# A change to a kernel

A Trainium2 kernel in Tile. Each change is traced through the code before it is run; then its result is given, and at the end why.

## The inputs

From the reference program:

~~~python
D_MODEL = 1024
BATCH = 1
SEQ = 256
DEPTH = 2
GRID_W = 64
Q_BLOCK = 128
HEAD_DIM = 64
ROPE_THETA = 10000.0
EPS = 1e-6
NEG_INF = -1e30
A_HEADS = 8
A_KV_HEADS = 2
B_HEADS = 8
B_BRANCHES = ((128, 1), (512, 4), (2048, 16))
NUM_BUCKETS = 32
REL_MAX_DISTANCE = 1024
C_HEADS = 16
C_Q_RANK = 256
C_KV_RANK = 128
C_NOPE_DIM = 64
C_ROPE_DIM = 32
C_V_DIM = 64
D_FF = 4 * D_MODEL
A_Q_W = A_HEADS * HEAD_DIM
A_KV_W = A_KV_HEADS * HEAD_DIM
B_W = B_HEADS * HEAD_DIM
AB_IN_W = A_Q_W + 2 * A_KV_W + 3 * B_W
AB_OUT_IN = A_Q_W + B_W
C_DOWN_W = C_Q_RANK + C_KV_RANK + C_ROPE_DIM
C_QK_DIM = C_NOPE_DIM + C_ROPE_DIM
C_OUT_IN = C_HEADS * C_V_DIM
N_EVEN = (DEPTH + 1) // 2
N_ODD = DEPTH // 2
N_EVEN_2 = (DEPTH + 1) // 2
N_ODD_2 = DEPTH // 2
MIX_WIDTH = D_MODEL
HALF = MIX_WIDTH // 2
ML_HEADS = 4
ML_HD = HALF // ML_HEADS
ML_CHUNK = 64
FOX_HEADS = 8
FOX_HD = HALF // FOX_HEADS
FOX_QBLOCK = 128
SSM_HEADDIM = 64
SSM_HEADS = HALF // SSM_HEADDIM
SSM_GROUPS = 2
SSM_CONV = 4
def setup_inputs(seed=0):
    out = dict(first_inputs(seed))
    for name, value in second_inputs(seed + 1).items():
        if name != "x":
            out[name + "_2"] = value
    return out
def setup_inputs(seed=0):
    import zlib
    import numpy as np
    out = dict(_drawn_inputs(seed))
    spreads = {}
    factors = {'norm_mix_g': 7.033,
     'a_q_norm_g': 8.0,
     'a_k_norm_g': 8.0,
     'c_q_norm_g': 8.0,
     'c_kv_norm_g': 8.0,
     'ev_ml_norm_2': 8.0,
     'od_conv_b_2': 8.0,
     'od_d_skip_2': 8.0,
     'od_ssm_norm_2': 8.0,
     'od_pool_b_2': 8.0,
     'od_pool_scale_2': 3.003,
     'ffn_conv_b_2': 6.512}
    for name, (base, spread) in spreads.items():
        noise = np.random.default_rng([zlib.crc32(name.encode()), seed]).standard_normal(out[name].shape)
        drawn = base * np.exp(spread * noise) if base else spread * noise
        out[name] = __import__('jax').numpy.asarray(drawn.astype(out[name].dtype))
    for name, factor in factors.items():
        out[name] = (out[name] * factor).astype(out[name].dtype)
    return out
~~~

## The kernel

This version passes the check below. Parts that the changes do not touch are left out, as marked.

~~~python
import math
from contextlib import ExitStack
import numpy as np
import concourse.bass as bass
import concourse.tile as tile
from concourse import mybir
from concourse._compat import with_exitstack
F32 = mybir.dt.float32
F32R = mybir.dt.float32r
AF = mybir.ActivationFunctionType
ALU = mybir.AluOpType
AX = mybir.AxisListType
P = 128
S = 256
D = 1024
KT = D // P
# ... lines 17 to 19 left out
RAWS = 3
# ... lines 21 to 25 left out
    return np.concatenate([np.arange(a, b) for a, b in spans])
def _mla_q_cols(pair):
    out = []
    for h in (2 * pair, 2 * pair + 1):
# ... lines 30 to 33 left out
        rope = [x1, x2, x2, x1]
        out += [nope, *rope] if h % 2 == 0 else [*rope, nope]
    return np.concatenate(out)
def weight_plan():
    plan = []
    def xs(name, idx, cols, kts=range(KT), nk=4):
# ... lines 40 to 56 left out
    def ffn(idx):
        cc = lambda t: _cols((128 * t, 128 * t + 128), (N_FF2 + 128 * t, N_FF2 + 128 * t + 128))
        xs("ffn_w_up_2", idx, np.concatenate([cc(0), cc(1)]))
        for i in range(1, 11):
            ws("ffn_w_up_2", idx, cc(2 * i))
            ws("ffn_w_up_2", idx, cc(2 * i + 1))
            if i >= 2:
                down("ffn_w_down_2", idx, [2 * (i - 2), 2 * (i - 2) + 1])
        for d in (9, 10):
            down("ffn_w_down_2", idx, [2 * d, 2 * d + 1])
# ... lines 67 to 100 left out
def lay_weights(inputs):
    parts, sizes = [], []
    src = {}
# ... lines 104 to 115 left out
    for name, idx, kts, cols in weight_plan():
        if "|" in name:
# ... lines 118 to 120 left out
            b = np.concatenate([block("c_w_uq", 0, [0, 1], qc), block("c_w_ukv", 0, [0], kn)], axis=1)
# ... lines 122 to 124 left out
        sizes.append(b.shape[1])
    return np.concatenate(parts), sizes
def shape_tables():
    f = np.float32
    t = {}
    def angles(pos, dim):
        inv = f(10000.0) ** (-np.arange(0, dim, 2, dtype=f) / f(dim))
        return pos.astype(f)[:, None] * inv[None, :].astype(f)
    def tok(a):
        return a.reshape(2, P, -1).transpose(1, 0, 2).reshape(P, -1).astype(f)
    row, col = np.repeat(np.arange(4), 64), np.tile(np.arange(64), 4)
    ang = np.concatenate([angles(row, 32), angles(col, 32)], axis=-1)
    c, s = np.cos(ang).astype(f), np.sin(ang).astype(f)
    t["rope_ax"] = np.concatenate([tok(np.concatenate([c, c], 1)), tok(np.concatenate([-s, s], 1))], axis=1)
    ang = angles(np.arange(S), 32)
    c, s = np.cos(ang).astype(f), np.sin(ang).astype(f)
    t["rope_k"] = np.concatenate([tok(np.concatenate([c, c], 1)), tok(np.concatenate([-s, s], 1))], axis=1)
    sc = f(96.0 ** -0.5)
    rope = np.concatenate([c.T, c.T, -s.T, s.T], 0) * sc
    ones = np.full((64, S), sc, f)
    t["rope_q"] = np.concatenate([np.concatenate([ones, rope], 0), np.concatenate([rope, ones], 0)], axis=1).astype(f)
    off = np.arange(-255, 256)
    n = np.abs(off)
    nf = np.maximum(n, 1).astype(f)
# ... lines 149 to 161 stand in the diff
    t["mask_s"] = np.concatenate([np.where(i[:, None] <= i[None, :], 0, NEG).astype(f), z], 1)
    pw = np.zeros((4, S, S), f)
    tt = np.arange(S)
    for g, w in enumerate((2, 4, 8, 16)):
        for a in range(S):
# ... lines 167 to 171 left out
    t["ident"] = np.eye(P, dtype=f)
    return {k: np.ascontiguousarray(v, dtype=f) for k, v in t.items()}
class Kern:
    def __init__(self, ctx, tc, a, sizes, stop=None):
# ... lines 176 to 178 left out
        self.wraw = pool("wraw", RAWS)
# ... lines 180 to 182 left out
        self.scrp = pool("scr", 1)
        self.gb = pool("gb", 2)
        self.tn = pool("tn", 24)
        psum = bass.MemoryType.PSUM
# ... lines 187 to 189 left out
        self.dram = pool("dram", 1, space=bass.MemoryType.DRAM)
        self.bg, self.bgcost, self.marks, self.deferred = [], 0.0, set(), []
        self.sizes = sizes
        self.off = np.concatenate([[0], np.cumsum([P * n for n in sizes])]).tolist()
        self.raw, self.w = {}, {}
        self.n_dma = self.n_split = self.n_free = 0
        self.freed = set()
        self.blocks = {}
        for i, (name, idx, *_) in enumerate(weight_plan()):
# ... lines 199 to 202 left out
    def ps(self, shape, kind="s"):
        pool = {"acc": self.p_acc, "s": self.p_s, "o": self.p_o}[kind]
        return pool.tile(shape, F32, tag=kind, name=kind)
    def scr(self, shape):
        return self.scrp.tile(shape, F32, tag="s4", name="s4", bufs=3)
    def scr2(self, shape):
        return self.scrp.tile(shape, F32, tag="s2", name="s2", bufs=5)
    def tiny(self, n):
        return self.tn.tile([P, n], F32, tag="tiny", name="tiny")
# ... lines 212 to 219 stand in the diff
                out=t[:, :n], in_=self.a["weights"][self.off[i]:self.off[i + 1]].rearrange("(p n) -> p n", p=P)
            )
            self.raw[i] = t
            self.n_dma += 1
    def split_step(self):
        i = self.n_split
        n = self.sizes[i]
# ... lines 227 to 231 left out
        raw = self.raw[i]
        a, b = self.part, min(self.part + SUB, n)
        self.nc.scalar.activation(out=hi[:, a:b], in_=raw[:, a:b], func=AF.Copy)
        self.nc.vector.tensor_tensor(out=lo[:, a:b], in0=raw[:, a:b], in1=hi[:, a:b].bitcast(F32), op=ALU.subtract)
        self.part = b
        if b == n:
            del self.raw[i]
            self.part = 0
            self.n_split += 1
            self.dmas()
    def can_split(self):
        return self.n_split < min(self.n_free + RING, len(self.sizes))
    def piece(self, name, nk):
        i = self.blocks[name].pop(0)
        while self.n_split <= i:
            assert self.can_split(), (name, i, self.n_free)
            self.split_step()
        n = self.sizes[i]
# ... lines 250 to 254 left out
        while self.n_free in self.freed:
# ... lines 256 to 282 left out
    def defer(self, ns, fn):
        self.deferred.append([ns, fn])
    def flush(self):
        while self.deferred:
            self.deferred.pop(0)[1]()
    def wait(self, mark):
        while mark not in self.marks:
            yield None
    def need(self, *marks):
        for mark in marks:
            while mark not in self.marks:
# ... lines 294 to 297 left out
    def mm(self, out, lhsT, rhs, start=True, stop=True):
        self.nc.tensor.matmul(out, lhsT=lhsT, rhs=rhs, start=start, stop=stop)
    def tr(self, out, in_):
        self.nc.tensor.transpose(out, in_, self.ident)
    def mm3x(self, out, xh, xl, wh, wl, start, stop):
        self.mm(out, xh, wh, start, False)
        self.mm(out, xh, wl, False, False)
        self.mm(out, xl, wh, False, stop)
    def mm3w(self, out, xh, xl, wh, wl, start, stop):
        self.mm(out, wh, xh, start, False)
        self.mm(out, wh, xl, False, False)
        self.mm(out, wl, xh, False, stop)
    def split_from(self, hi, lo, src):
        self.nc.scalar.activation(out=hi, in_=src, func=AF.Copy)
        self.nc.vector.tensor_tensor(out=lo, in0=src, in1=hi.bitcast(F32), op=ALU.subtract)
    def xt_tile(self):
        t = self.xp.tile([P, 2, KT, S], F32R, tag="xt", name="xt")
        return t
    def unit_x(self, w, xt, ncols, npieces, post, mid=None, kind="acc"):
# ... lines 317 to 324 stand in the diff
                    pieces.append(self.piece(w, nk))
# ... lines 326 to 331 stand in the diff
                if h == 1:
                    self.free(pieces[j])
            post(h, acc)
    def unit_w(self, w, xt, post, kind="acc", nkt=KT):
        pc = self.piece(w, nkt)
        _, wh, wl = pc
        acc = self.ps([P, 2, S], kind)
        for j in range(2):
            for kt in range(nkt):
                self.mm3w(acc[:, j], xt[:, 0, kt], xt[:, 1, kt], wh[:, kt, j * P:j * P + P],
                          wl[:, kt, j * P:j * P + P], kt == 0, kt == nkt - 1)
                self.tick(3 * 109)
        self.free(pc)
        post(acc)
    def down_piece(self, acc, pc, x, h, start, stop, cs=(0, 1)):
        _, wh, wl = pc
# ... lines 348 to 354 left out
    def down_last(self, acc, pcs, xs, post, mid, start=False):
        n = len(pcs)
        for h in range(2):
            for c in range(2):
                for i in range(n):
                    if h == 1 and c == 1 and i == n - 1:
                        mid()
                    self.down_piece(acc, pcs[i], xs[i], h, start and i == 0, i == n - 1, (c,))
                post(h, c, acc[h][c])
# ... lines 364 to 383 stand in the diff
        return g
    def rms_part(self, h, g, dst):
        nc, res = self.nc, self.res
        ss = self.tiny(2)
        junk = self.scr2([P, 512])
        for c in range(2):
            nc.scalar.activation(out=junk, in_=res[:, h, c * 512:c * 512 + 512], func=AF.Square,
                                 accum_out=ss[:, c:c + 1])
        tot = self.tiny(1)
        nc.vector.tensor_tensor(out=tot, in0=ss[:, 0:1], in1=ss[:, 1:2], op=ALU.add)
        rs = self.rstd(tot, 1.0 / D, 0)
        for c in range(2):
            sl = slice(c * 512, c * 512 + 512)
            nc.vector.scalar_tensor_tensor(out=dst[:, sl], in0=res[:, h, sl], scalar=rs, in1=g[:, sl],
                                           op0=ALU.mult, op1=ALU.mult)
    def ln_part(self, h, g, b, st):
        nc, res = self.nc, self.res
        mv = self.tiny(2)
        nc.vector.bn_aggr(out=mv, in_=st)
        rs = self.rstd(mv[:, 1:2], 1.0, 1)
        for c in range(2):
            sl = slice(c * 512, c * 512 + 512)
            nc.vector.scalar_tensor_tensor(out=res[:, h, sl], in0=res[:, h, sl], scalar=mv[:, 0:1], in1=g[:, sl],
                                           op0=ALU.subtract, op1=ALU.mult)
            nc.vector.scalar_tensor_tensor(out=res[:, h, sl], in0=res[:, h, sl], scalar=rs, in1=b[:, sl],
                                           op0=ALU.mult, op1=ALU.add)
    def tr_half(self, src, xt, h, cs=(0, 1)):
        for c in cs:
            p = self.ps([P, 4, P])
            for k in range(4):
                kt = 4 * c + k
                self.tr(p[:, k], src[:, kt * P:kt * P + P])
            t = slice(h * P, h * P + P)
            self.split_from(xt[:, 0, 4 * c:4 * c + 4, t], xt[:, 1, 4 * c:4 * c + 4, t], p)
    def ffn(self, xt, part_b, gated, layer, post, mid):
        up_w, down_w = [((n + "_2") if gated else n, layer) for n in (("ffn_w_up", "ffn_w_down") if gated else ("mlp_w1", "mlp_w2"))]
        nc = self.nc
        hT = self.xp.tile([P, 4, 2, 2, S], F32R, tag="xt", name="hT")
        if gated:
            cw = self.lay.tile([P, 22, 2, 4], F32, tag="cw", name="cw")
            nc.sync.dma_start(out=cw, in_=self.a["ffn_conv"][layer].rearrange("p (t g f) -> p t g f", t=22, g=2))
            nu = 22
        else:
            nu = 16
        def up_mlp(u, p):
            r = self.lay.tile([P, 512], F32, tag="r", name="r", bufs=2)
# ... lines 430 to 450 left out
        up = up_ffn if gated else up_mlp
        slot = (lambda u: u // 2) if gated else (lambda u: u)
# ... lines 453 to 459 left out
        self.unit_x(up_w, xt, 512, 2, post0, part_b, kind="s")
# ... lines 461 to 490 left out
    def exp_rows(self, p, src, nb, hh, n, scale=1.0):
# ... lines 492 to 496 left out
    def attend(self, npairs, prep, logits, v, out, name, add=None, causal=False):
# ... lines 498 to 500 left out
        def stage_s(i, h):
            n = P if causal and h == 0 else S
            ps = self.ps([P, 2, S])
# ... lines 504 to 512 left out
            else:
                for j in range(2):
                    nb = self.tiny(1)
                    nc.vector.tensor_tensor_reduce(out=pr[:, j, :n], in0=ps[:, j, :n], in1=add(i, h, j), scale=-1.0,
                                                   scalar=3e38, op0=ALU.add, op1=ALU.min, accum_out=nb)
                    self.exp_rows(pr[:, j, :n], pr[:, j, :n], nb, j, n, scale=-1.0)
        def stage_t(i, h):
            if h == 0:
                pt[i] = self.scr([P, 2, 2, S])
            nk = 1 if causal and h == 0 else 2
            pr = pm.pop((i, h))
            ps = self.ps([P, 2, 2, P])
            for j in range(2):
                for k in range(nk):
                    self.tr(ps[:, j, k], pr[:, j, k * P:k * P + P])
            yield 2 * nk * 109
            dst = pt[i][:, :, 0:nk, h * P:h * P + P]
            if h == 0:
                nc.scalar.activation(out=dst, in_=ps[:, :, 0:nk], func=AF.Copy)
            else:
                nc.vector.tensor_copy(out=dst, in_=ps[:, :, 0:nk])
        def stage_o(i):
            t = pt.pop(i)
            o = self.ps([P, S], "o")
            if causal:
                for j in range(2):
                    self.mm(o, v(i, j, 0), t[:, j, 0], j == 0, False)
                for j in range(2):
                    self.mm(o[:, P:], v(i, j, 1), t[:, j, 1, P:], False, j == 1)
                yield 6 * 216
            else:
                for j in range(2):
                    for k in range(2):
                        self.mm(o, v(i, j, k), t[:, j, k], j + k == 0, j + k == 2)
                yield 4 * 432
# ... lines 548 to 565 stand in the diff
        src = [None, None]
        box = {}
        def post(h, c, acc):
            sl = slice(c * 512, c * 512 + 512)
            nc.vector.tensor_tensor(out=self.res[:, h, sl], in0=acc, in1=self.res[:, h, sl], op=ALU.add)
            if c == 1:
                src[h] = self.res[:, h] if in_place else self.scr([P, D])
                self.rms_part(h, g, src[h])
        def mid():
            box["xt"] = self.xt_tile()
            self.tr_half(src[0], box["xt"], 0)
        def part_b():
            self.tr_half(src[1], box["xt"], 1)
        return post, mid, part_b, box
    def close_ln(self, which, layer, last=False):
        nc = self.nc
        g = self.gain(f"{which}_g_2", layer * D)
        b = self.gain(f"{which}_b_2", layer * D)
        box = {}
        st = [self.tiny(12), self.tiny(12)]
        def post(h, c, acc):
            sl = slice(c * 512, c * 512 + 512)
            nc.vector.scalar_tensor_tensor(out=self.res[:, h, sl], in0=self.res[:, h, sl], scalar=ALPHA, in1=acc,
                                           op0=ALU.mult, op1=ALU.add)
            nc.vector.bn_stats(out=st[h][:, 6 * c:6 * c + 6], in_=self.res[:, h, sl])
            if c == 1:
                self.ln_part(h, g, b, st[h])
                if last:
                    nc.sync.dma_start(out=self.a["out"][h * P:h * P + P, :], in_=self.res[:, h])
        def mid():
            if not last:
                box["xt"] = self.xt_tile()
                self.tr_half(self.res[:, 0], box["xt"], 0)
        def part_b():
            self.tr_half(self.res[:, 1], box["xt"], 1)
        return post, mid, part_b, box
    def project(self, w, oT, order, needs, close):
        post, mid, part_b, box = close
        acc = [[self.ps([P, 512], "acc") for _ in range(2)] for _ in range(2)]
        x = lambda d: (lambda k: (oT[:, 0, order[d] * 2 + k], oT[:, 1, order[d] * 2 + k]))
        for d in range(2):
            self.need(*needs(order[d]))
            pc = self.piece(w, 2)
            for h in range(2):
                self.down_piece(acc, pc, x(d), h, d == 0, False)
            self.free(pc)
        self.need(*needs(order[2]), *needs(order[3]))
        pcs = [self.piece(w, 2), self.piece(w, 2)]
        self.down_last(acc, pcs, [x(2), x(3)], post, mid)
        return part_b, box
    def finish(self, stage):
        if self.stop == stage:
            for h in range(2):
                self.nc.sync.dma_start(out=self.a["out"][h * P:h * P + P, :], in_=self.res[:, h])
            return True
        return False
    def run(self):
        nc, a = self.nc, self.a
# ... lines 624 to 635 stand in the diff
        if self.finish("mix0"):
            return
        close = self.close_rms("norm_mix_g", D)
        with self.tc.tile_pool(name="f0", bufs=1) as self.lay:
            self.ffn(box["xt"], part_b, False, 0, close[0], close[1])
        if self.finish("mlp0"):
            return
        part_b, box = close[2:]
        with self.tc.tile_pool(name="l1", bufs=1) as self.lay:
            part_b, box = self.layer1(box["xt"], part_b)
        if self.finish("mix1"):
            return
        close = self.close_rms("final_norm_g", 0, in_place=True)
        with self.tc.tile_pool(name="f1", bufs=1) as self.lay:
            self.ffn(box["xt"], part_b, False, 1, close[0], close[1])
        if self.finish("first"):
            return
        part_b, box = close[2:]
        with self.tc.tile_pool(name="l2", bufs=1) as self.lay:
            part_b, box = self.layer2(box["xt"], part_b)
        if self.finish("mix2"):
            return
        close = self.close_ln("ln2", 0)
        with self.tc.tile_pool(name="f2", bufs=1) as self.lay:
            self.ffn(box["xt"], part_b, True, 0, close[0], close[1])
        if self.finish("ffn0"):
            return
        part_b, box = close[2:]
        with self.tc.tile_pool(name="l3", bufs=1) as self.lay:
            part_b, box = self.layer3(box["xt"], part_b)
        if self.finish("mix3"):
            return
        close = self.close_ln("ln2", 1, last=True)
        with self.tc.tile_pool(name="f3", bufs=1) as self.lay:
            self.ffn(box["xt"], part_b, True, 1, close[0], close[1])
# ... lines 671 to 704 stand in the diff
                nc.gpsimd.tensor_tensor(out=tab[:, i, s], in0=rope[:, s],
                                        in1=gq[:, i, s].unsqueeze(1).to_broadcast([P, 2, 64]), op=ALU.mult)
        qaT = L([P, 4, S], "qT", bufs=2)
        kaT = L([P, 2, 2, S], "kaT")
        va = L([P, 2, 2, 192], "va")
        nc.gpsimd.memset(va, 0.0)
        qbT = L([P, 4, S], "qT", bufs=2)
        kbT = L([P, 4, 2, S], "kbT")
        vb = L([P, 2, 4, 192], "vb")
# ... lines 714 to 730 stand in the diff
            return t1, rs, t2
        def post_q(h, acc):
            t1, rs, t2 = normed_rope(acc.rearrange("p (n d) -> p n d", d=64), 0, h, 8, 0.125)
            nc.vector.tensor_tensor(out=t2, in0=t1, in1=rs.unsqueeze(2).to_broadcast([P, 8, 64]), op=ALU.mult)
            def go():
                p = self.ps([P, 4, P])
# ... lines 737 to 740 left out
            self.defer(4000, go)
        def post_kv(h, acc):
            t1, rs, t2 = normed_rope(acc[:, :128].rearrange("p (n d) -> p n d", d=64), 1, h, 2, 1.0)
            kk = self.scr2([P, 2, 256])
            kv = kk.rearrange("p g (e d) -> p g e d", d=64)
            nc.gpsimd.memset(kv[:, :, 1:3], 0.0)
            for e in (0, 3):
                nc.vector.tensor_tensor(out=kv[:, :, e], in0=t1, in1=rs.unsqueeze(2).to_broadcast([P, 2, 64]), op=ALU.mult)
# ... lines 749 to 751 left out
            def go():
                p = self.ps([P, 2, 2, P])
# ... lines 754 to 757 left out
                if h == 1:
                    self.marks.add("ka")
            if h == 0:
                self.defer(2000, go)
            else:
                self.defer(3500, go)
        self.unit_x(("ab_w_in", 0), xt, 512, 2, post_q, lambda: self.tr_half(xs[1], xt, 1))
        self.unit_x(("ab_w_in", 0), xt, 256, 1, post_kv)
        none = lambda i: iter(())
        out_a = lambda i: (oT[:, 0, i], oT[:, 1, i])
        out_b = lambda i: (oT[:, 0, 4 + i], oT[:, 1, 4 + i])
        def gqa():
            yield from self.wait("ka")
            def logits(i, h, p):
                for j in range(2):
                    self.mm(p[:, j], qaT[:, i, h * P:h * P + P], kaT[:, i // 2, j])
# ... lines 774 to 797 stand in the diff
            self.unit_w(("ab_w_in", 0), xt, lambda p, i=i: nc.scalar.activation(out=qbT[:, 2 * i:2 * i + 2], in_=p, func=AF.Copy, scale=0.125))
        def post_k(p, i):
            nc.scalar.activation(out=kbT[0:64, 2 * i:2 * i + 2, 0], in_=p[0:64], func=AF.Copy)
            nc.vector.tensor_copy(out=kbT[64:128, 2 * i:2 * i + 2, 1], in_=p[64:128])
        for i in range(2):
            self.unit_w(("ab_w_in", 0), xt, lambda p, i=i: post_k(p, i))
        def post_v(h, acc):
            vv = vb[:, h].rearrange("p g (e d) -> p g e d", d=64)
            nc.scalar.activation(out=vv[:, :, 0:3:2], in_=acc.rearrange("p (g e d) -> p g e d", g=4, e=2), func=AF.Copy)
            if h == 1:
                self.marks.add("vb")
# ... lines 809 to 812 left out
    def layer1(self, xt, part_b):
        nc, a, lay = self.nc, self.a, self.lay
        L = lambda shape, name, **k: lay.tile(shape, F32, tag=name, name=name, **k)
# ... lines 816 to 828 left out
        def post(h, acc):
            ss = self.tiny(2)
            junk = self.scr2([P, 256])
# ... lines 832 to 854 left out
        def values(h, pc):
            _, wh, wl = pc
# ... lines 857 to 874 left out
        oT = self.xt_tile()
        qT = {}
        wq = {}
        def prep(i):
            if i % 2 == 0:
                wq[i // 2] = self.piece(("c_w_uq|c_w_ukv", 0), 1)
            _, wh, wl = wq[i // 2]
            wh, wl = wh[:, 0], wl[:, 0]
            pq, pk = self.ps([P, 2, S]), self.ps([P, S])
# ... lines 884 to 898 left out
        def logits(i, h, p):
            for j in range(2):
                self.mm(p[:, j], qT[i][:, j, h * P:h * P + P], kT[:, i % 2, j])
        self.bg.append(self.attend(8, prep, logits, lambda i, j, k: v[:, k, i, 64 * j:64 * j + P],
                                   lambda i: (oT[:, 0, i], oT[:, 1, i]), "c"))
        self.ratio = 3.0
        return self.project(("c_w_out", 0), oT, [0, 1, 2, 3], lambda d: [("c", 2 * d), ("c", 2 * d + 1)], self.close_rms("norm_mlp_g", D))
    def log1p_exp(self, shape, x, name):
# ... lines 907 to 923 stand in the diff
        L = lambda shape, name, **k: lay.tile(shape, F32, tag=name, name=name, **k)
        def rows(*src):
            t = self.gb.tile([P, D], F32, tag="g", name="g")
            for i, (nm, off, n) in enumerate(src):
                self.bcast(t[:, i * 512:i * 512 + n], nm, off, n)
# ... lines 929 to 940 left out
        b_mv, b_mo = rows(("ev_b_in_2", 1024, D))
# ... lines 942 to 945 left out
        self.unit_x(("ev_w_in_2", 0), xt, 512, 2, post_mv, part_b)
        gr = L([P, 2, 16], "gr")
        gtok = self.scr2([P, 2, 2, P])
        nc.gpsimd.memset(gtok, 0.0)
        gT = self.scr2([P, 2, S])
# ... lines 951 to 1000 left out
        st = L([P, 8, 6], "st")
        oT = self.xt_tile()
        def mlstm():
            yield from self.wait("mqk")
            yield from self.wait("gates")
            wt = {}
            def one(n):
                p = self.ps([P, 384])
                self.mm(p[:, 0:256], qk[:, n, 0:P], qk[:, 4 + n])
                self.mm(p[:, 256:384], qk[:, n, P:], qk[:, 4 + n, P:])
                m = self.ps([P, S])
                self.mm(m, self.ident[:, n:n + 1].to_broadcast([P, P]), gs[:, 2])
                yield 1080
                w = self.scr2([P, 384])
# ... lines 1015 to 1021 left out
            def two(n):
                w = wt.pop(n)
                o = self.ps([P, 2, 130], "o")
                self.mm(o[:, 0, 0:129], w[:, 0:P], mv[:, 0, n, 0:129])
                self.mm(o[:, 1, 0:129], w[:, P:256], mv[:, 0, n, 0:129], True, False)
                self.mm(o[:, 1, 0:129], w[:, 256:384], mv[:, 1, n, 0:129], False, True)
                yield 660
                d = self.tiny(2)
# ... lines 1030 to 1033 left out
                nc.vector.tensor_tensor(out=dst, in0=o[:, :, 0:P], in1=d.unsqueeze(2).to_broadcast([P, 2, P]), op=ALU.mult)
                for h in range(2):
                    nc.vector.bn_stats(out=st[:, 4 * h + n], in_=hml[:, h, n * P:n * P + P])
            for n in range(5):
                if n < 4:
                    yield from one(n)
                if n:
                    yield from two(n - 1)
# ... lines 1042 to 1050 stand in the diff
                    dst = hml[:, h, n * P:n * P + P]
                    m = 4 * h + n
                    nc.vector.tensor_scalar(out=dst, in0=dst, scalar1=mvar[:, m, 0:1], scalar2=rs[:, m:m + 1],
                                            op0=ALU.subtract, op1=ALU.mult)
                nc.vector.tensor_tensor(out=hml[:, h], in0=hml[:, h], in1=gate[:, h], op=ALU.mult)
            for x in range(8):
                yield 500
            for h in range(2):
                p = self.ps([P, 4, P])
# ... lines 1060 to 1077 left out
        b_fq, b_fk = rows(("ev_b_in_2", 2056, D))
        fT = [None, L([P, 8, S], "t8b")]
        def post_fkq(kq, b):
            def post(h, acc):
                t = self.scr([P, 8, 66])
# ... lines 1083 to 1112 left out
        def fox():
            yield from self.wait("fv")
            yield from self.wait("fqk")
# ... lines 1116 to 1126 left out
    def layer3(self, xt, part_b):
        nc, a, lay = self.nc, self.a, self.lay
        L = lambda shape, name, **k: lay.tile(shape, F32, tag=name, name=name, **k)
# ... lines 1130 to 1222 left out
        def ssd():
            yield from self.wait("dt")
# ... lines 1225 to 1231 left out
            def one(n):
                m = self.ps([P, S])
                self.mm(m, self.ident[:, n:n + 1].to_broadcast([P, P]), acs)
                yield 432
                w = wt[n] = self.scr2([P, 384])
# ... lines 1237 to 1243 left out
            yield from self.wait("x")
            o = None
            for n in range(9):
                if n < 8:
                    yield from one(n)
# ... lines 1249 to 1252 left out
                if m % 4 == 0:
                    o = self.ps([P, 2, 256], "o")
                sl, so = slice(64 * m, 64 * m + 64), slice(64 * (m % 4), 64 * (m % 4) + 64)
                self.mm(o[:, 0, so], w[:, 0:P], xd[:, 0, sl])
                self.mm(o[:, 1, so], w[:, P:256], xd[:, 0, sl], True, False)
                self.mm(o[:, 1, so], w[:, 256:384], xd[:, 1, sl], False, True)
                yield 640
                if m % 4 == 3:
                    g = m // 4
                    sg = slice(256 * g, 256 * g + 256)
                    for h in range(2):
                        v4 = lambda t: t[:, h, sg].rearrange("p (n d) -> p n d", d=64)
                        nc.gpsimd.tensor_tensor(out=v4(x), in0=v4(x),
# ... lines 1266 to 1277 stand in the diff
                yield 600
            for h in range(2):
                p = self.ps([P, 4, P])
                for k in range(4):
                    self.tr(p[:, k], y[:, h, k * P:k * P + P])
# ... lines 1283 to 1294 left out
        u = self.scr([P, 2, 512])
# ... lines 1296 to 1298 left out
        def pools():
            for i in range(2):
                p = self.ps([P, 2, S])
                for j in range(2):
                    g = 2 * i + j
                    self.mm(p[:, j], u[:, 0, g * P:g * P + P], pw0[:, g], True, False)
                    self.mm(p[:, j, P:], u[:, 1, g * P:g * P + P], pw1[:, g], False, True)
                yield 1300
                t = self.scr2([P, 2, S])
                nc.scalar.activation(out=t, in_=p, func=AF.Copy)
                for _ in range(2):
# ... lines 1310 to 1333 left out
def kernel(**inputs):
# ... lines 1335 to 1346 left out
    w, sizes = lay_weights(inp)
# ... lines 1348 to 1368 left out
~~~

## The check

Each version is built for the chip and then run in the instruction-level simulator with its race detector on. The run must end, and the outputs must be finite and agree with the reference within bounds. A version can fail by a data race, a semaphore race, a deadlock, NaN or inf, wrong values, a read of memory that it has not written, or a refusal by the build. The simulator fills memory that was never written with NaN and refuses most reads of bytes that still belong to an earlier tile. Tile gives a tile its slot at its first write; tiles of one tag take their slots in the order in which the code first writes them, while other ready work may be reordered; a deadlock over slots is found when the kernel is built.

## Change 1, to the kernel above

~~~diff
--- before.py
+++ after.py
@@ -149,13 +149,13 @@
     large = 8 + (np.log(nf / f(8)) / f(math.log(128.0)) * f(8)).astype(np.int32)
     large = np.minimum(large, 15)
     bucket = np.where(off > 0, 16, 0) + np.where(n < 8, n, large)
-    oh = np.zeros((P, 512), f)
+    oh = np.zeros((32, 512), f)
     oh[bucket, np.arange(511)] = 1.0
     t["onehot"] = oh
     cnt = (n <= 64).astype(int) + (off % 4 == 0) + (off % 16 == 0)
     lnc = np.full(512, NEG, f)
     lnc[:511] = np.where(cnt > 0, np.log(np.maximum(cnt, 1)), NEG)
-    t["lncount"] = np.broadcast_to(lnc, (P, 512)).astype(f)
+    t["lncount"] = np.broadcast_to(lnc, (8, 512)).astype(f)
     i = np.arange(P)
     z = np.zeros((P, P), f)
     t["mask_q"] = np.concatenate([z, np.where(i[None, :] <= i[:, None], 0, NEG).astype(f)], 1)
@@ -212,8 +212,8 @@
     def bcast(self, out, name, off, n):
         src = self.a[name]
         self.nc.sync.dma_start(out=out, in_=bass.AP(tensor=src.tensor, offset=src.offset + off, ap=[[0, P], [1, n]]))
-    def dmas(self):
-        while self.n_dma < min(self.n_split + RAWS, len(self.sizes)):
+    def dmas(self, n=RAWS):
+        while self.n_dma < min(self.n_split + n, len(self.sizes)):
             i, n = self.n_dma, self.sizes[self.n_dma]
             t = self.wraw.tile([P, PIECE], F32, tag="raw", name="raw")
             self.nc.sync.dma_start(
@@ -317,8 +317,6 @@
         nk = KT // npieces
         pieces = []
         for h in range(2):
-            if h == 1 and mid:
-                mid()
             acc = self.ps([P, 512], kind)
             for j in range(npieces):
                 if h == 0:
@@ -326,6 +324,8 @@
                 _, wh, wl = pieces[j]
                 for k in range(nk):
                     kt = j * nk + k
+                    if mid and h == 0 and kt == KT - 2:
+                        mid()
                     self.mm3x(acc[:, :ncols], xt[:, 0, kt, h * P:h * P + P], xt[:, 1, kt, h * P:h * P + P],
                               wh[:, k], wl[:, k], kt == 0, kt == KT - 1)
                     self.tick(3 * max(ncols, 256) / 2.4)
@@ -364,20 +364,11 @@
         self.free(*pcs)
     def rstd(self, ss, scale, eps):
         nc = self.nc
-        sd, rs = self.tiny(1), self.tiny(1)
+        n = ss.shape[-1]
+        sd, rs = self.tiny(n), self.tiny(n)
         nc.scalar.activation(out=sd, in_=ss, func=AF.Sqrt, scale=scale, bias=self.eps[:, eps:eps + 1])
         nc.vector.reciprocal(out=rs, in_=sd)
         return rs
-    def rstd_dve(self, out, x, n):
-        nc = self.nc
-        I32 = mybir.dt.int32
-        y, u = out, self.tiny(n)
-        nc.vector.tensor_scalar(out=y.bitcast(I32), in0=x.bitcast(I32), scalar1=-0.5, scalar2=float(0x5F3759DF),
-                                op0=ALU.mult, op1=ALU.add)
-        for i in range(4):
-            nc.vector.tensor_tensor(out=u, in0=y, in1=y, op=ALU.mult)
-            nc.vector.scalar_tensor_tensor(out=u, in0=u, scalar=0.5, in1=x, op0=ALU.mult, op1=ALU.mult)
-            nc.vector.scalar_tensor_tensor(out=y, in0=u, scalar=1.5, in1=y, op0=ALU.subtract, op1=ALU.mult)
     def gain(self, name, off):
         g = self.gb.tile([P, D], F32, tag="g", name="g")
         self.bcast(g, name, off, D)
@@ -548,18 +539,18 @@
             hi, lo = out(i)
             self.split_from(hi, lo, o)
             self.marks.add((name, i))
-        for i in range(npairs + 1):
+        for i in range(npairs + 2):
             if i < npairs:
                 yield from prep(i)
                 yield from stage_s(i, 0)
-            if i:
-                yield from stage_t(i - 1, 1)
+            if 1 <= i <= npairs:
+                yield from stage_t(i - 1, 0)
+            if i >= 2:
+                yield from stage_o(i - 2)
             if i < npairs:
                 yield from stage_s(i, 1)
-            if i:
-                yield from stage_o(i - 1)
-            if i < npairs:
-                yield from stage_t(i, 0)
+            if 1 <= i <= npairs:
+                yield from stage_t(i - 1, 1)
     def close_rms(self, name, off, in_place=False):
         nc = self.nc
         g = self.gain(name, off)
@@ -624,12 +615,14 @@
         self.res = self.big.tile([P, 2, D], F32, name="res")
         self.ident = self.const.tile([P, P], F32, name="ident")
         self.eps = self.const.tile([P, 2], F32, name="eps")
-        for h in range(2):
-            nc.sync.dma_start(out=self.res[:, h], in_=a["x"][h * P:h * P + P, :])
-        nc.sync.dma_start(out=self.ident, in_=a["ident"])
         nc.vector.memset(self.eps[:, 0:1], 1e-6)
         nc.vector.memset(self.eps[:, 1:2], 1e-5)
+        nc.scalar.preload_act_table(AF.Sqrt)
+        nc.sync.dma_start(out=self.res[:, 0], in_=a["x"][0:P, :])
         g0 = self.gain("norm_mix_g", 0)
+        nc.sync.dma_start(out=self.ident, in_=a["ident"])
+        self.dmas(1)
+        nc.sync.dma_start(out=self.res[:, 1], in_=a["x"][P:S, :])
         self.dmas()
         with self.tc.tile_pool(name="l0", bufs=1) as self.lay:
             part_b, box = self.layer0(g0)
@@ -671,34 +664,31 @@
     def layer0(self, g0):
         nc, a, lay = self.nc, self.a, self.lay
         L = lambda shape, name, **k: lay.tile(shape, F32, tag=name, name=name, **k)
-        rb = L([32, 8], "rb")
-        oh = self.scr2([P, 512])
-        lnc = self.scr2([P, 512])
-        nc.sync.dma_start(out=rb, in_=a["rel_bias"])
-        nc.sync.dma_start(out=oh, in_=a["onehot"])
-        nc.sync.dma_start(out=lnc, in_=a["lncount"])
-        rope = self.scr2([P, 2, 2, 64])
+        xt = self.xt_tile()
+        xs = [self.scr([P, D]) for _ in range(2)]
+        for h in range(2):
+            self.rms_part(h, g0, xs[h])
+        self.tr_half(xs[0], xt, 0)
+        rope, gq = self.scr2([P, 2, 2, 64]), self.scr2([P, 2, 2, 64])
         nc.sync.dma_start(out=rope, in_=a["rope_ax"].rearrange("p (s h d) -> p s h d", s=2, h=2))
-        gq = self.scr2([P, 2, 2, 64])
         for i, nm in enumerate(("a_q_norm_g", "a_k_norm_g")):
             self.bcast(gq[:, i, 0], nm, 0, 64)
             self.bcast(gq[:, i, 1, 0:32], nm, 32, 32)
             self.bcast(gq[:, i, 1, 32:64], nm, 0, 32)
-        xt = self.xt_tile()
-        xs = [self.scr([P, D]) for _ in range(2)]
-        for h in range(2):
-            self.rms_part(h, g0, xs[h])
-            if h == 0:
-                bp = self.ps([8, 512])
-                self.mm(bp, rb, oh[:32])
-                f8 = self.scr2([8, 512])
-                nc.vector.tensor_tensor(out=f8, in0=bp, in1=lnc[:8], op=ALU.add)
-                self.tr_half(xs[0], xt, 0)
+        rb, tmp = L([32, 8], "rb"), L([32, 3, 512], "vb")
+        oh, lnc, f8 = tmp[:, 0], tmp[:8, 1], tmp[:8, 2]
+        nc.sync.dma_start(out=rb, in_=a["rel_bias"])
+        nc.sync.dma_start(out=oh, in_=a["onehot"])
+        nc.sync.dma_start(out=lnc, in_=a["lncount"])
         fd = self.dram.tile([8, 512], F32, name="fd")
         gd = self.dram.tile([8, P * 512], F32, name="gd")
-        nc.sync.dma_start(out=fd, in_=f8)
-        fda = fd[:, :]
-        nc.sync.dma_start(out=gd[:, :].rearrange("h (p j) -> h p j", p=P), in_=fda.unsqueeze(1).to_broadcast([8, P, 512]))
+        def biases():
+            p = self.ps([8, 512])
+            self.mm(p, rb, oh)
+            nc.vector.tensor_tensor(out=f8, in0=p, in1=lnc, op=ALU.add)
+            nc.sync.dma_start(out=fd, in_=f8)
+            nc.sync.dma_start(out=gd[:, :].rearrange("h (p j) -> h p j", p=P),
+                              in_=fd[:, :].unsqueeze(1).to_broadcast([8, P, 512]))
         tab = L([P, 2, 2, 2, 64], "tab")
         for i in range(2):
             for s in range(2):
@@ -714,17 +704,17 @@
         nc.gpsimd.memset(kbT, 0.0)
         nc.gpsimd.memset(vb, 0.0)
         oT = self.xt_tile()
+        self.defer(3000, biases)
         def normed_rope(src, i, h, n, scale):
             sq, t1, t2 = (self.scr2([P, n, 64]) for _ in range(3))
-            ss, rs = self.tiny(n), self.tiny(n)
+            ss = self.tiny(n)
             nc.scalar.activation(out=sq, in_=src, func=AF.Square)
             bc = lambda x: x.unsqueeze(1).to_broadcast([P, n, x.shape[-1]])
+            nc.vector.tensor_reduce(out=ss, in_=sq, axis=AX.X, op=ALU.add)
+            rs = self.rstd(ss, 1.0 / 64, 0)
             nc.vector.tensor_tensor(out=t1, in0=src, in1=bc(tab[:, i, 0, h]), op=ALU.mult)
             nc.vector.tensor_tensor(out=t2[:, :, 0:32], in0=src[:, :, 32:64], in1=bc(tab[:, i, 1, h, 0:32]), op=ALU.mult)
             nc.vector.tensor_tensor(out=t2[:, :, 32:64], in0=src[:, :, 0:32], in1=bc(tab[:, i, 1, h, 32:64]), op=ALU.mult)
-            nc.vector.tensor_reduce(out=ss, in_=sq, axis=AX.X, op=ALU.add)
-            nc.vector.tensor_scalar(out=ss, in0=ss, scalar1=1.0 / 64, scalar2=1e-6, op0=ALU.mult, op1=ALU.add)
-            self.rstd_dve(rs, ss, n)
             if scale != 1.0:
                 nc.vector.tensor_scalar(out=rs, in0=rs, scalar1=scale, scalar2=None, op0=ALU.mult)
             nc.vector.tensor_tensor(out=t1, in0=t1, in1=t2, op=ALU.add)
@@ -774,24 +764,24 @@
             yield from self.attend(4, none, logits, lambda i, j, k: va[:, k, i // 2, 64 * j:64 * j + P], out_a, "a")
         ft = {}
         def load_f(i):
-            for j in range(2):
-                t = self.scr2([P, 384])
-                g = gd[2 * i + j:2 * i + j + 1, :]
-                nc.sync.dma_start(out=t, in_=bass.AP(tensor=g.tensor, offset=g.offset + 127, ap=[[511, P], [1, 384]]))
-                ft[i, j] = t
+            t = self.scr([P, 2, 384]) if i == 2 else self.gb.tile([P, 2, 384], F32, tag="g", name="ft")
+            g = gd[2 * i:2 * i + 2, :]
+            nc.sync.dma_start(out=t, in_=bass.AP(tensor=g.tensor, offset=g.offset + 127, ap=[[511, P], [P * 512, 2], [1, 384]]))
+            ft[i] = t
         def dil():
             yield from self.wait("vb")
-            load_f(0)
             def prep(i):
-                if i:
-                    load_f(i)
+                if i == 1:
+                    load_f(3)
                 return
                 yield
             def logits(i, h, p):
                 for j in range(2):
                     self.mm(p[:, j], qbT[:, i, h * P:h * P + P], kbT[:, i, j])
-            add = lambda i, h, j: ft[i, j][:, P:P + S] if h == 0 else ft[i, j][:, 0:S]
+            add = lambda i, h, j: ft[i][:, j, P:P + S] if h == 0 else ft[i][:, j, 0:S]
             yield from self.attend(4, prep, logits, lambda i, j, k: vb[:, k, i, 64 * j:64 * j + P], out_b, "b", add=add)
+        for i in range(3):
+            load_f(i)
         self.bg += [gqa(), dil()]
         self.ratio = 0.8
         for i in range(2):
@@ -907,17 +897,19 @@
         nc = self.nc
         T = lambda n: self.lay.tile(shape, F32, tag=name + n, name=name + n)
         e, z, z2, q = T("e"), T("z"), T("z2"), T("q")
+        gp = nc.gpsimd
         nc.scalar.activation(out=e, in_=x, func=AF.Abs)
         nc.scalar.activation(out=e, in_=e, func=AF.Exp, scale=-1.0)
         nc.vector.tensor_scalar(out=z, in0=e, scalar1=2.0, scalar2=None, op0=ALU.add)
         nc.vector.reciprocal(out=z, in_=z)
-        nc.vector.tensor_tensor(out=z, in0=z, in1=e, op=ALU.mult)
-        nc.vector.tensor_tensor(out=z2, in0=z, in1=z, op=ALU.mult)
-        nc.vector.tensor_scalar(out=q, in0=z2, scalar1=1.0 / 17, scalar2=None, op0=ALU.mult)
-        for n in (15, 13, 11, 9, 7, 5, 3):
-            nc.vector.scalar_tensor_tensor(out=q, in0=q, scalar=1.0 / n, in1=z2, op0=ALU.add, op1=ALU.mult)
-        nc.vector.scalar_tensor_tensor(out=q, in0=q, scalar=1.0, in1=z, op0=ALU.add, op1=ALU.mult)
-        nc.vector.tensor_scalar(out=q, in0=q, scalar1=2.0, scalar2=None, op0=ALU.mult)
+        gp.tensor_tensor(out=z, in0=z, in1=e, op=ALU.mult)
+        gp.tensor_tensor(out=z2, in0=z, in1=z, op=ALU.mult)
+        gp.tensor_scalar(out=q, in0=z2, scalar1=1.0 / 17, scalar2=1.0 / 15, op0=ALU.mult, op1=ALU.add)
+        for n in (13, 11, 9, 7, 5, 3, 1):
+            gp.tensor_tensor(out=q, in0=q, in1=z2, op=ALU.mult)
+            gp.tensor_scalar(out=q, in0=q, scalar1=1.0 / n, scalar2=None, op0=ALU.add)
+        gp.tensor_tensor(out=q, in0=q, in1=z, op=ALU.mult)
+        gp.tensor_scalar(out=q, in0=q, scalar1=2.0, scalar2=None, op0=ALU.mult)
         return q
     def layer2(self, xt, part_b):
         nc, a, lay = self.nc, self.a, self.lay
@@ -1042,9 +1034,7 @@
             mvar = L([P, 8, 2], "mvar")
             for n in range(8):
                 nc.vector.bn_aggr(out=mvar[:, n], in_=st[:, n])
-            var, rs = self.tiny(8), self.tiny(8)
-            nc.vector.tensor_scalar(out=var, in0=mvar[:, :, 1], scalar1=1e-5, scalar2=None, op0=ALU.add)
-            self.rstd_dve(rs, var, 8)
+            rs = self.rstd(mvar[:, :, 1], 1.0, 1)
             yield from self.wait("mo")
             for h in range(2):
                 for n in range(4):
@@ -1266,12 +1256,11 @@
                                                 in1=b8[:, 2, 4 * g:4 * g + 4].unsqueeze(2).to_broadcast([P, 4, 64]), op=ALU.mult)
                         nc.vector.tensor_tensor(out=y[:, h, sg], in0=o[:, h], in1=x[:, h, sg], op=ALU.add)
                         nc.vector.tensor_tensor(out=y[:, h, sg], in0=y[:, h, sg], in1=zs[:, h, sg], op=ALU.mult)
-            ss, rs = self.tiny(2), self.tiny(2)
+            ss = self.tiny(2)
             for h in range(2):
                 junk = self.scr2([P, 512])
                 nc.scalar.activation(out=junk, in_=y[:, h], func=AF.Square, accum_out=ss[:, h:h + 1])
-            nc.vector.tensor_scalar(out=ss, in0=ss, scalar1=1.0 / 512, scalar2=1e-5, op0=ALU.mult, op1=ALU.add)
-            self.rstd_dve(rs, ss, 2)
+            rs = self.rstd(ss, 1.0 / 512, 1)
             for h in range(2):
                 nc.vector.scalar_tensor_tensor(out=y[:, h], in0=y[:, h], scalar=rs[:, h:h + 1], in1=sn, op0=ALU.mult, op1=ALU.mult)
             for _ in range(8):
~~~

### Trace

1. Hunks in order.
 - `shape_tables`: `onehot` becomes (32, 512), `lncount` (8, 512).
 - `dmas(self, n=RAWS)`: loop bound is now the argument `n`; tag `raw`, 3 slots.
 - `unit_x`: `mid()` moves from before h = 1 to h = 0, `kt == KT - 2`; PSUM tags `acc`/`s`, the `xt` tile.
 - `rstd`: width from `ss.shape[-1]`; `rstd_dve` removed.
 - `attend`: loop of `npairs + 2`, stages reordered; tags `s4`, PSUM `s`, `o`.
 - `run`: load order, `preload_act_table`, `dmas(1)`.
 - `layer0`: bias tables into a `vb`-tagged tile, deferred `biases`, `ft` tiles in tags `g` and `s4`.
 - `log1p_exp`: chain moved to GpSimd.
 - `mlstm`, `ssd`, `normed_rope`: `rstd` calls.

2. Tables. `bucket` is at most 16 + 15 = 31, so `oh[bucket, np.arange(511)]` fits 32 rows. `oh = tmp[:, 0]` is [32, 512] and `lnc = tmp[:8, 1]` is [8, 512], matching the new arrays. No printed line reads the removed rows.

3. `dmas`. The body has `i, n = self.n_dma, self.sizes[self.n_dma]`, which overwrites the argument `n`. Call `dmas(1)`: n_split = 0, test 0 < min(1, len) holds; then n becomes the size of piece 0, a column count in the hundreds or more. The second test is 1 < min(0 + size, len), true, and the loop goes on. So the first call traces far more than one weight load, while `raw` has 3 slots. Does this lose data or deadlock?

4. Data first. `self.raw[i] = t` keeps each piece under its own index, `split_step` reads `self.raw[i]`, and `n_dma` advances once per load. Each piece is still loaded once from `self.off[i]`. Most later calls of `dmas()` find little or nothing to do.

5. Slots next. raw[3] waits for the release of raw[0], which waits for the two split instructions of piece 0. Those need a ring slot and raw[0] only, never raw[3]. A middle piece, say 40, waits for the splits of 37; the last waits for the third from last. Raw writes, splits and ring frees run in one ascending order, so the graph has no cycle.
 The remaining danger is the sync queue: the load of `res[:, 1]` is traced after these loads. If raw[3] sat ahead of it in a strict queue, the Square of `res[:, 1]` could sit ahead of the split of raw[0] on ScalarE, and the queues would lock. Tile orders ready work by itself and the writes of one tag keep code order, so the `res` load may go before the blocked raw[3]. Under that rule it closes; it stays the largest risk.

6. `unit_x`. For npieces = 2, nk = 4, kt = 6 occurs once with h = 0 (j = 1, k = 2); for npieces = 1 once as well. At that point `mid` writes `xt[..., 128:256]`, while h = 0 reads columns 0 to 127 only; h = 1 reads after the write is traced. The transposes fall between matmuls of an open group. The Trainium skill's PSUM page says `first_mm` clears the bank it writes; `self.ps` gives the transposes separate tiles, and PSUM tiles are padded to a bank, so the open group keeps its bits. With `kind="s"` the open tile takes one slot and `tr_half` needs one at a time. The buffer count of `p_s` is left out; two suffice.

7. `rstd`. `mvar[:, :, 1]` gives n = 8, `ss` in `ssd` 2, `ss` in `normed_rope` 8 or 2, and `[P, 1]` operands 1. Bias index 0 is 1e-6 and 1 is 1e-5, the same constants as the removed lines: (1/64, 1e-6), 1e-5, (1/512, 1e-5). The skill's ScalarE page calls the sqrt budget loose but measures at most 58 ULP in [1,2), a few parts per million. No printed call of `rstd_dve` remains.

8. `attend`, npairs = 4.
 - i = 0: s(0,0), s(0,1).
 - i = 1: s(1,0), t(0,0), s(1,1), t(0,1).
 - i = 2: s(2,0), t(1,0), o(0), s(2,1), t(1,1).
 - i = 4: t(3,0), o(2), t(3,1). i = 5: o(3).
 Every `pm.pop((i, h))` follows its s stage and every o follows both t stages. Two `pt` tiles are live when t(i-1,0) precedes o(i-2). Up to three probability tiles are live; their allocation line is left out, and their readers need no later probability tile, so they drain.

9. `run`. `eps` is written before its first `rstd`; `ident` and both halves of `res` are loaded before their first traced reads. `preload_act_table` is a new name whose definition is not printed; the Trainium skill does not say whether the builder has it, though a table load is a real ScalarE instruction.

10. The `vb` tag has one slot. `tmp` is 3 × 512 × 4 = 6144 bytes per partition; `vb` is 2 × 4 × 192 × 4 = 6144, so there is no growth. `memset(vb)` is traced before `biases` touches `tmp`: is the slot taken too soon? A release depends on all accessors, including the later add and the `fd` store, so the memset waits. Nothing in `biases` reads `vb` or a result that needs it: `rb`, `oh`, `lnc`, one PSUM tile. No cycle.

11. Does `biases` run before `load_f(0)`? It is the first deferred item, at 3000 ns. `post_q`'s unit ticks 640 ns per step, 16 steps, 10240 in all, and the next unit 5120 more, before `load_f`. The body of `tick` is left out; by the printed costs the item is long due. Tile then orders the `fd` store, `gd` broadcast and `ft` loads.

12. `load_f` bounds. Partition 127 reads from 127 + 127 × 511 = 65024 through 65407, below 65536; head step `P * 512` is the row length of `gd`. `[P, 2, 384]` is 3072 bytes, under the 4096 of tags `g` and `s4`. The slices P:P+S and 0:S stay within 384.

13. Slots of `ft`. Tag `g` (2 slots): g0, ft0, ft1, then the closing gain and ft3 in some order. ft1 needs g0, done after `rms_part`. The next two need ft0 and ft1, released by the logits of pairs 0 and 1, which need neither gain nor ft3. Tag `s4` (3 slots): ft2 plus two `pt` tiles is three exactly; later `pt` tiles wait for o stages that do not wait for them. ft2 goes after pair 2. No cycle found.

14. `log1p_exp`. Starting at z2/17 + 1/15, n = 13, 11, 9, 7, 5, 3, 1 gives the same series ending in 1, then × z × 2. All operands are `lay` SBUF tiles, so GpSimd touches no PSUM; Tile supplies the waits between dependent Pool instructions that the skill asks for.

15. Weighing. No wrong value, unwritten read or slot cycle follows from the printed lines. First in rank is the shadowed `n` of step 3, which floods tag `raw` and would lock only under strict queue order; then the unseen `preload_act_table`. The riskiest new access is `biases` using `tmp` after `memset(vb)` is traced, closed by the release that depends on all accessors. The forecast is a pass, with a slot deadlock as the main alternative.

Verdict before the run: it passes the check (chance of passing: 64 in 100).

### Result

The version deadlocked.

~~~text
DeadlockException: Deadlock detected!
Tile raw_108 (needed by I-109, InstDMACopy from kernel.py::219) is waiting for a slot of tag 'raw' (without tag= or offset=, a tile's tag is its name) of pool 'wraw' (bufs=3); all of that tag's slots are held by raw_102, raw_104, raw_106.
If the tiles on a line above must be live at the same time, raise bufs= for their tag or give some of them another tag.
  line 1354, in kernel: with _tile.TileContext(nc) as tc:
~~~

## Trying a fix

Step 3 found the shadowed `n`, and step 5 the strict-queue lock. `raw_108` at kernel.py::219 is likely the fourth piece load, `raw_102`, `raw_104` and `raw_106` the first three, filling `bufs=3`. A repair must keep the look-ahead separate from the piece width.

~~~diff
--- before.py
+++ after.py
@@ -213,6 +213,6 @@
         src = self.a[name]
         self.nc.sync.dma_start(out=out, in_=bass.AP(tensor=src.tensor, offset=src.offset + off, ap=[[0, P], [1, n]]))
-    def dmas(self, n=RAWS):
-        while self.n_dma < min(self.n_split + n, len(self.sizes)):
+    def dmas(self, ahead=RAWS):
+        while self.n_dma < min(self.n_split + ahead, len(self.sizes)):
             i, n = self.n_dma, self.sizes[self.n_dma]
             t = self.wraw.tile([P, PIECE], F32, tag="raw", name="raw")
~~~

`dmas(1)` now traces one load and the following `dmas()` two more, so three `raw` tiles precede any split, matching three slots. Each later call follows a completed split and adds one. The main remaining risk is a slot cycle that this deadlock hid: `tmp` is still used by `biases` after `memset(vb)` is traced, and `ft` tiles share tags `g` and `s4`. Both orders appear to drain, so a pass is likely. Chance of passing: 84 in 100.

The patched version passed the check.

The pass confirms that the overwritten `n` set off the deadlock; it does not show which edge closed the cycle, and the patched version was not run on a chip. Renaming the argument cures the fault and gives up nothing: `dmas(1)` still asks for one load. "Each later call follows a completed split and adds one" fails at the end of the plan, where `len(self.sizes)` caps the bound and nothing is added. No other printed place needs the same mend.

## Why change 1 failed

The deciding rule is that a tag with three slots takes a fourth load only after one of the three is released, that a release waits for all accessors of its tile, and that on an engine held to the written order a load waiting for a slot holds up everything written after it. The slot count comes from `RAWS = 3` and the `bufs=3` of the message, and the message reports the wait; the release is Tile's, as step 10 states it. Before the change the loop also reassigned `n`, but its bound read `RAWS`, so the assignment could not move it.

On a chip. The build stops while the instructions are being ordered, so no program exists and nothing reaches a chip.

The trace in hindsight. Step 5 drew the cycle that likely occurred and then closed it with "so the `res` load may go before the blocked raw[3]". That turned a permission to reorder ready work into a promise that a later load on `nc.sync` will pass one waiting for a slot. Nothing printed promises it.

The printed order was warning enough: `self.dmas(1)` stands before the load of `self.res[:, 1]`, both on `nc.sync`, and the splits that free a slot are traced later, by `split_step`, once the units of `layer0` begin. A loop meant to load one piece ahead, yet tracing far more than three, breaks its own purpose.

Step 5's "so the graph has no cycle" looked at raw writes, splits and ring frees, leaving engine order out. Two of its counts are also wrong: with three slots the last load waits for the fourth from last, not the third, and a piece has two split instructions for each `SUB` columns, not always two in all. Step 15 ranked the fault first and still forecast a pass. The patched version's pass shows that `preload_act_table`, left open there, exists, and that the `tmp` tile under the `vb` tag held up in the check.

To carry over. When a loop bound becomes a parameter, check that the body does not reassign that name. If the loop then traces more loads of a tag than it has slots before their releasing reads, do not rely on reordering to let a later load on the same queue pass the blocked one.
